# A change to a kernel

A Trainium2 kernel in Tile for eight cores. Each change is traced through the code before it is run; then its result is given, and at the end why.

## The inputs

From the reference program:

~~~python
D_MODEL = 2048
BATCH = 1
SEQ = 1024
DEPTH = 1
GRID_W = 64
CTX_LEN = 256
N_MOD = 6
ATT_HEADS = 8
ATT_HEAD_DIM = 64
ATT_V_DIM = 2 * ATT_HEAD_DIM
QK_WIDTH = ATT_HEADS * 2 * ATT_HEAD_DIM
ATT_WIDTH = ATT_HEADS * ATT_V_DIM
Q_BLOCK = 128
ROPE_BASE = 10000.0
AXIS_ROT = ATT_HEAD_DIM // 2
POOL_WINDOWS = (2, 4, 8, 16)
POOL_GROUPS = len(POOL_WINDOWS)
POOL_WIDTH = D_MODEL // 4
POOL_GROUP_DIM = POOL_WIDTH // POOL_GROUPS
CONV_WIDTH = D_MODEL // 4
CONV_K = 3
MIX_WIDTH = ATT_WIDTH + POOL_WIDTH + CONV_WIDTH
IN_WIDTH = 2 * QK_WIDTH + ATT_WIDTH + POOL_WIDTH + 3 * CONV_WIDTH
SPLIT_POINTS = (QK_WIDTH, 2 * QK_WIDTH, 2 * QK_WIDTH + ATT_WIDTH,
                2 * QK_WIDTH + ATT_WIDTH + POOL_WIDTH,
                2 * QK_WIDTH + ATT_WIDTH + POOL_WIDTH + CONV_WIDTH,
                2 * QK_WIDTH + ATT_WIDTH + POOL_WIDTH + 2 * CONV_WIDTH)
N_EXPERTS = 16
EXPERT_FF = 1024
CAP_FACTOR = 2
EPS = 1e-6
kernel_name = 'hybrid_parallel_group_dit_block'
def setup_float32(seed: int = 0) -> dict:
    key = jax.random.key(0)
    ks = jax.random.split(key, 24)
    nrm = lambda k, s: jax.random.normal(k, s, jnp.float32)
    D, L = D_MODEL, DEPTH
    return {
        'x': nrm(ks[0], (BATCH, SEQ, D)),
        'c': nrm(ks[1], (BATCH, D)),
        'ctx': nrm(ks[2], (BATCH, CTX_LEN, D)),
        'c_ctx': nrm(ks[3], (D,)),
        'w_ada': nrm(ks[4], (L, D, N_MOD * D)) * (0.5 * D ** -0.5),
        'b_ada': nrm(ks[5], (L, N_MOD * D)) * 0.02,
        'norm1_g': 1.0 + 0.02 * nrm(ks[6], (L, D)),
        'norm2_g': 1.0 + 0.02 * nrm(ks[7], (L, D)),
        'w_in': nrm(ks[8], (L, D, IN_WIDTH)) * D ** -0.5,
        'w_out': nrm(ks[9], (L, MIX_WIDTH, D)) * MIX_WIDTH ** -0.5,
        'lambda_q1': 0.1 * nrm(ks[10], (L, ATT_HEAD_DIM)),
        'lambda_k1': 0.1 * nrm(ks[11], (L, ATT_HEAD_DIM)),
        'lambda_q2': 0.1 * nrm(ks[12], (L, ATT_HEAD_DIM)),
        'lambda_k2': 0.1 * nrm(ks[13], (L, ATT_HEAD_DIM)),
        'subln_g': 1.0 + 0.02 * nrm(ks[14], (L, ATT_V_DIM)),
        'pool_w': nrm(ks[15], (L, POOL_GROUPS, POOL_GROUP_DIM, POOL_GROUP_DIM)) * POOL_GROUP_DIM ** -0.5,
        'pool_scale': 1.0 + 0.1 * nrm(ks[16], (L, POOL_WIDTH)),
        'conv_w': nrm(ks[17], (L, CONV_K, CONV_WIDTH)) * CONV_K ** -0.5,
        'w_router': nrm(ks[18], (L, D, N_EXPERTS)) * D ** -0.5,
        'w_gate': nrm(ks[19], (L, N_EXPERTS, D, EXPERT_FF)) * D ** -0.5,
        'w_up': nrm(ks[20], (L, N_EXPERTS, D, EXPERT_FF)) * D ** -0.5,
        'w_down': nrm(ks[21], (L, N_EXPERTS, EXPERT_FF, D)) * EXPERT_FF ** -0.5,
        'final_g': 1.0 + 0.02 * nrm(ks[22], (D,)),
    }
def setup_float32(seed=0):
    import zlib
    import numpy as np
    out = dict(_drawn_inputs(seed))
    spreads = {}
    factors = {'norm1_g': 6.595,
     'norm2_g': 28.19,
     'lambda_q1': 200.0,
     'lambda_k1': 2.9,
     'lambda_q2': 47.152,
     'lambda_k2': 25.696,
     'subln_g': 174.259,
     'pool_scale': 22.465,
     'final_g': 22.914,
     'ctx': 2.851,
     'c_ctx': 4.211}
    for name, (base, spread) in spreads.items():
        noise = np.random.default_rng([zlib.crc32(name.encode()), seed]).standard_normal(out[name].shape)
        drawn = base * np.exp(spread * noise) if base else spread * noise
        out[name] = __import__('jax').numpy.asarray(drawn.astype(out[name].dtype))
    for name, factor in factors.items():
        out[name] = (out[name] * factor).astype(out[name].dtype)
    return out
def setup_inputs():
    return {k: jnp.asarray(v).astype(jnp.bfloat16) for k, v in setup_float32(0).items()}
~~~

## The kernel

This version passes the check below. Parts that the changes do not touch are left out, as marked.

~~~python
import numpy as np
import concourse.bass as bass
from concourse import mybir
from concourse.replica_groups import get_cc_xor_peer_info
BF = mybir.dt.bfloat16
F16 = mybir.dt.float16
F32 = mybir.dt.float32
U32 = mybir.dt.uint32
ACT = mybir.ActivationFunctionType
ALU = mybir.AluOpType
AX = mybir.AxisListType
ALL = ("core_a", "core_b", "hbm")
G8 = [list(range(8))]
MIXS = 1.0 / 32.0
HS = 1.0 / 64.0
EPS = 1e-6
# ... lines 17 to 69 left out
def kernel(tc, ins, outs):
    nc = tc.nc
    mm = nc.tensor.matmul
    tr = nc.tensor.transpose
    act = nc.scalar.activation
    V = nc.vector
    P = nc.gpsimd
# ... lines 77 to 88 left out
    def coll(*sends):
        outs_ = [o for o, _, _ in sends]
        with tc.collective(replica_groups=G8, shared_outs=outs_, sems=len(sends)) as cc:
            incs = []
            for sem, (o, i, kw) in zip(cc.sems, sends):
                incs.append(cc.remote_dma_broadcast_einops(o, i, remote_sem=sem, **kw))
            for sem, inc, (o, _, _) in zip(cc.sems, incs, sends):
                cc.wait_inc(sem, inc, acquire=[o])
            return list(cc.triggers)
    def behind(dma, *insts):
        for i in insts:
            tc.add_manual_dep(dma.ins, i.ins.name, mybir.DependencyInfo(
                mybir.DependencyClass.Sync, mybir.DependencyReason.DATA), reason="load order")
    def order(a, b):
        tc.add_manual_dep(a.ins, b.ins.name, mybir.DependencyInfo(
            mybir.DependencyClass.NoSync, mybir.DependencyReason.DATA), reason="issue order")
    pid = nc.sync.partition_id()
    from contextlib import ExitStack
    with ExitStack() as es:
        per = es.enter_context(tc.sbuf_pool(name="per", bufs=1))
        arena = es.enter_context(tc.sbuf_pool(name="arena", bufs=1))
        dr = es.enter_context(tc.tile_pool(name="dr", bufs=1, space=bass.MemoryType.DRAM))
        def at(kb, shape, dt, name):
            return arena.tile(shape, dt, name=name, offset=int(kb * 1024))
        import itertools
        uid = itertools.count()
        def stile(slot, name):
            return at(8 * slot, [128, 4096], BF, name)
        wslot = [9, 10, 11, 12, 13, 14, 0, 1]
        dma = nc.sync.dma_start
        xmy = per.tile([128, 2048], BF, name="xmy")
        dma(out=xmy[:], in_=ins["x"][0])
        ctxmy = at(168, [32, 2048], BF, "ctxmy")
        dma(out=ctxmy[:], in_=ins["ctx"][0])
        cvec = per.tile([32, 128], BF, name="cvec")
        dma(out=cvec[0:16, :], in_=ins["c"][0].rearrange("(k p) -> k p", p=128))
        dma(out=cvec[16:32, :], in_=ins["c_ctx"].rearrange("(k p) -> k p", p=128))
        f16c = per.tile([128, 7, 128], F16, name="f16c")
        dma(out=f16c[:], in_=f16_d[:, :, :])
        id16 = f16c[:, 0, :]
        ones16 = f16c[:, 6, :]
        wada = ins["w_ada"][0].rearrange("(k p) (j c) -> p k j c", p=128, j=6)
        ada = {}
        def load_ada(j):
            t = stile(9 + j, f"ada{j}")
            v = t[:].rearrange("p (k c) -> p k c", k=16)
            d = dma(out=v, in_=wada[:, :, j, bass.ds(pid * 256, 256)])
# ... lines 136 to 139 left out
        vecs = per.tile([128, 128], BF, name="vecs")
        dma(out=vecs[0:96, :], in_=ins["b_ada"][0].rearrange("(k p) -> k p", p=128))
        dma(out=vecs[96:112, :], in_=ins["norm1_g"][0].rearrange("(k p) -> k p", p=128))
        dma(out=vecs[112:128, :], in_=ins["norm2_g"][0].rearrange("(k p) -> k p", p=128))
        f32c = per.tile([128, 2, 128], F32, name="f32c")
        dma(out=f32c[:], in_=f32_d[:, :, :])
        id32 = f32c[:, 0, :]
        win = ins["w_in"][0].rearrange("(k p) c -> p k c", p=128)
        wqk = at(48, [128, 16, 256], BF, "wqk")
        wvpc = at(56, [128, 16, 448], BF, "wvpc")
        lamv = per.tile([1, 4, 64], BF, name="lamv")
        sublng = per.tile([128, 128], BF, name="sublng")
        csT = at(120, [128, 2, 1024], F32, "csT")
        band = per.tile([128, 5, 128], F16, name="band")
# ... lines 154 to 160 stand in the diff
        fgs = per.tile([128, 256], F32, name="fgs")
        def load_rest(first):
            ds = [dma(out=wvpc[:, :, 0:128], in_=win[:, :, bass.ds(pid * 128 + 2048, 128)]),
                  dma(out=csT[:], in_=cs_d[:, :, :]),
                  dma(out=wvpc[:, :, 128:256], in_=win[:, :, bass.ds((pid // 2) * 128 + 3072, 128)])]
            for i in range(3):
                ds.append(dma(out=wvpc[:, :, 256 + 64 * i:320 + 64 * i],
                              in_=win[:, :, bass.ds(pid * 64 + 3584 + 512 * i, 64)]))
            for i, nme in enumerate(("lambda_q1", "lambda_k1", "lambda_q2", "lambda_k2")):
                ds.append(dma(out=lamv[:, i, :], in_=ins[nme][:, :]))
            ds.append(dma(out=sublng[:], in_=ins["subln_g"][:, :].to_broadcast([128, 128])))
            ds.append(dma(out=band[:], in_=band_d[bass.ds(pid, 1), :, :, :].rearrange("o p b t -> p (o b) t")))
            ds.append(dma(out=poolw[:], in_=ins["pool_w"][0, 0]))
# ... lines 174 to 181 stand in the diff
                ds.append(load_ada(j))
            ds.append(dma(out=finalg[:], in_=ins["final_g"][:].unsqueeze(0)[:, bass.ds(pid * 256, 256)].to_broadcast([128, 256])))
            for d in ds:
# ... lines 185 to 191 stand in the diff
        Ka = [at(136.5 + 2.5 * m, [65, 1280], F16, f"Ka{m}") for m in range(2)]
        VP = at(141.5, [128, 10, 260], F16, "VP")
        nlam = per.tile([128, 1], F32, name="nlam")
        gsub = per.tile([128, 128], F32, name="gsub")
        ps1 = tc.psum_pool(name="ps1", bufs=8)
# ... lines 197 to 204 left out
        junk2 = at(152, [32, 2048], BF, "junk2")
        warm = per.tile([1, 2], F32, name="warm")
        V.memset(warm[:], 1.0)
        act(warm[:, 1:2], warm[:, 0:1], ACT.Square)
        V.memset(ss[:], 1.0)
        act(junk[:], xmy[:, 0:1024], ACT.Square, accum_out=ss[:, 0:1])
        V.scalar_tensor_tensor(xt0j[:], xmy[:, 1024:2048], 1.0, xmy[:, 1024:2048], ALU.mult, ALU.mult,
                               accum_out=ss[:, 2:3])
        V.tensor_tensor(ss[:, 0:1], ss[:, 0:1], ss[:, 2:3], ALU.add)
# ... lines 214 to 216 left out
        V.tensor_scalar(rs[:], ss[:, 0:1], 1.0 / 2048, EPS, ALU.mult, ALU.add)
        P.tensor_tensor(rs[:], rs[:], mhalf[:, 0:1], ALU.pow)
        act(junk2[:], ctxmy[:], ACT.Square, accum_out=ssc[:])
        V.tensor_scalar(rc_[:], ssc[:], 1.0 / 2048, EPS, ALU.mult, ALU.add)
        P.tensor_tensor(rc_[:], rc_[:], mhalf[0:32, 0:1], ALU.pow)
        csil = per.tile([32, 128], F16, name="csil")
        act(csil[:], cvec[:], ACT.Silu)
        pt = acc((128, 32), F16)
        tr(pt[:], csil[:], id16[0:32, 0:32])
        scT = per.tile([128, 32], F16, name="scT")
        V.tensor_copy(scT[:], pt[:])
# ... lines 228 to 232 left out
        for h in range(4):
            hs_ = slice(h * 512, (h + 1) * 512)
            V.tensor_scalar(xh[:, hs_], xmy[:, hs_], rs[:, 0:1], None, ALU.mult)
            act(ch[:, hs_], ctxmy[:, hs_], ACT.Copy, scale=rc_[:])
            pt = acc((128, 4, 160), F16)
            for k in range(4):
                kk = h * 4 + k
                ti = tr(pt[:, k, 0:128], xh[:, kk * 128:(kk + 1) * 128], id16)
# ... lines 241 to 257 left out
        pt = acc((128, 128), F32)
        order(tr(pt[:], vecf[:], id32), ti)
        vT = per.tile([128, 128], F32, name="vT")
# ... lines 261 to 265 left out
        with tc.collective(replica_groups=G8, shared_outs=[t[:] for t in xT] + [M01[:]], sems=5) as cc:
# ... lines 267 to 272 left out
            nm01 = cc.remote_dma_broadcast_einops(M01[:], m01[:], remote_sem=cc.sems[4], repeat="R p f -> S p R f")
# ... lines 274 to 288 left out
        v3 = lambda ap: ap.rearrange("p (r k) -> p r k", k=2)
# ... lines 290 to 316 left out
        def values(i):
            pv = acc((128, 128))
            for k in range(16):
                a = cT[:, k, i * 128:(i + 1) * 128] if i < 2 else xT[k // 4][:, i - 2, k % 4, 0:128]
                mm(pv[:], a, wvpc[:, k, 0:128], start=(k == 0), stop=(k == 15))
            act(VP[:, i, 0:128], pv[:], ACT.Copy)
        idb = per.tile([128, 128], BF, name="idb")
        V.tensor_copy(idb[:], id16)
# ... lines 325 to 328 left out
        for dst, off, src, sc in ((Ks, 256, pk, 1.0), (Qs, 0, pq, 0.125)):
            for th in range(2):
                raw16 = at((160, 161)[th], [128, 512], F16, f"rah{off}{th}")
                act(raw16[:], src[th][:], ACT.Copy, scale=sc)
# ... lines 333 to 335 left out
                mm(psw[:], swap16[:], raw16[:], start=True, stop=True)
# ... lines 337 to 340 left out
                (P if th == 0 else V).tensor_tensor(dst[:, off + th * 512:off + (th + 1) * 512], t1[:], t2[:], ALU.add)
        wpT = at(152, [128, 16, 128], BF, "wpT")
        def fold(h):
            pt = acc((128, 4, 128), BF)
            for k in range(4):
                tr(pt[:, k, :], wvpc[:, 4 * h + k, 128:256], idb[:])
            act(wpT[:, 4 * h:4 * h + 4, :], pt[:], ACT.Copy)
        def folded(h):
            pf = acc((128, 8, 64))
            for k in range(8):
                mm(pf[:, k, :], wpT[:, 8 * h + k, :], poolw[:], start=True, stop=True)
# ... lines 352 to 359 left out
        psA = tc.psum_pool(name="psA", bufs=2, reuse_waits="tile")
        ppA = psA.__enter__()
        def one(shape, dt=F32):
            return ppA.tile(list(shape), dt, name="sB", tag="sB")
        cvf = at(120, [128, 8, 192], F32, "cvf")
        nm = per.tile([128, 2, 8], F32, name="nm")
        def score_rows(i):
# ... lines 367 to 373 stand in the diff
            for m in range(2):
                pr = one([1, 512])
                for i in range(4):
                    tr(pr[:, i * 128:(i + 1) * 128], nm[:, m, qh * 4 + i:qh * 4 + i + 1], id32)
                act(Qa[m][64:65, qh * 512:(qh + 1) * 512], pr[:], ACT.Copy)
        pTs = {}
        def exp_unit(qh, m, k0, n, tile):
# ... lines 381 to 386 left out
            for a in range(n):
                mm(tile[:, a * 512:(a + 1) * 512], Ka[m][:, (k0 + a) * 128:(k0 + a + 1) * 128],
                   Qa[m][:, qh * 512:(qh + 1) * 512], start=True, stop=True)
            t, a0 = pTs[qh, m][k0]
            act(t[:, a0:a0 + n, :].rearrange("p a b -> p (a b)"), tile[:, 0:n * 512], ACT.Exp)
        onesb3 = per.tile([3, 128], BF, name="onesb3")
# ... lines 393 to 419 stand in the diff
            for k in range(16):
                mm(pv[:], xT[k // 4][:, i, k % 4, 0:128], wvpc[:, k, 192:448], start=(k == 0), stop=(k == 15))
            act(VP[:, 2 + i, 130:194], pv[:, 0:64], ACT.Copy)
            act(cvf[:, i, :], pv[:, 64:256], ACT.Copy)
            if i < 7:
                score_rows(i + 1)
            if i == 2:
                lp = per.tile([1, 2, 64], F32, name="lp")
                lv = lamv[:].rearrange("o (a b) c -> o a b c", a=2)
                order(V.tensor_tensor(lp[:], lv[:, :, 0, :], lv[:, :, 1, :], ALU.mult), lastr)
                ls = per.tile([1, 2], F32, name="ls")
                V.tensor_reduce(ls[:], lp[:], AX.X, ALU.add)
# ... lines 432 to 434 left out
                V.tensor_scalar(l1[:], l1[:], -(0.8 - 0.6), None, ALU.add)
# ... lines 436 to 438 left out
                pnl = one((128, 1))
                mm(pnl[:], ones1[:], l1[:], start=True, stop=True)
                V.tensor_copy(nlam[:], pnl[:])
                order(V.tensor_scalar(gsub[:], sublng[:], 0.8 * MIXS, None, ALU.mult), lastr)
# ... lines 443 to 449 stand in the diff
                max_rows(0)
            if i == 7:
# ... lines 452 to 457 stand in the diff
            seq = [(i, (0 if 0 < j < 7 else (1 if j == 0 else 2)) if i == j else (3 if i == j - 1 else 4))
                   for i in (j - 1, j, j + 1) if 0 <= i < 8]
            for n, (i, b) in enumerate(seq):
                mm(py[:, j, :], band[:, b, :], VP[:, 2 + i, 130:194], start=(n == 0), stop=(n == len(seq) - 1))
        run_units(8, 10)
        V.scalar_tensor_tensor(yc[:, :, 0:64], py[:], MIXS, pscale[:].unsqueeze(1).to_broadcast([128, 8, 64]),
# ... lines 464 to 468 left out
        for j in range(3):
            P.tensor_tensor(zj[:, j], z[:], convw[:, j, :].unsqueeze(1).to_broadcast([128, 8, 64]), ALU.mult)
        pcv = one((128, 8, 64))
        for i in range(8):
            seq = [(2, 0, i), (0, 1, i), (4, 2, i)]
            if i > 0:
                seq.append((3, 0, i - 1))
            if i < 7:
                seq.append((5, 2, i + 1))
            for n, (c, j, s) in enumerate(seq):
                mm(pcv[:, i, :], f16c[:, c, :], zj[:, j, s, :], start=(n == 0), stop=(n == len(seq) - 1))
        V.scalar_tensor_tensor(yc[:, :, 64:128], pcv[:], MIXS, cvf[:, :, 0:64], ALU.mult, ALU.mult)
        pt = one((128, 8, 128), F16)
        for i in range(8):
# ... lines 483 to 496 stand in the diff
        S2h = per.tile([128, 16], F16, name="S2h")
        V.tensor_copy(S2h[:], S2[:])
        wo = ins["w_out"][0]
        wot = []
        for i in range(4):
            t = stile(wslot[i], f"wo{i}")
            v = t[:].rearrange("p (k c) -> p k c", k=2)
            for b, base in enumerate((1024, 1536)):
                dwo = nc.sync.dma_start(out=v[64 * b:64 * b + 64],
                                  in_=wo[base + 128 * i:base + 128 * i + 128, :].rearrange("(k p) c -> p k c", p=64))
                behind(dwo, mkr)
            wot.append(v)
        for i in range(4):
# ... lines 510 to 512 left out
            wot.append(v)
        mixT0 = at(70, [128, 1024], F16, "mixT0")
        ahs = {}
        def attend(qh, new, fill=lambda: None):
            tv = at(120, [128, 4, 128], F32, f"tv{qh}")
            atn = at((122, 126)[qh], [128, 4, 128], F32, f"at{qh}")
            ah = at(124 + qh, [128, 4, 128], F16, f"ah{qh}")
            for j2 in range(2):
                jp = slice(2 * j2, 2 * j2 + 2)
                for m in range(2):
                    pT = pTs[qh, m]
                    po = new([128, 2, 129])
                    for j in range(2):
                        jj = j2 * 2 + j
                        for kt in range(10):
                            mm(po[:, j, :], pT[kt][0][:, pT[kt][1], jj * 128:(jj + 1) * 128], VP[:, kt, 0:129],
                               start=(kt == 0), stop=(kt == 9))
                    fill()
                    r = per.tile([128, 2], F32, name="r", bufs=2)
                    V.reciprocal(r[:], po[:, :, 128])
                    if m == 0:
                        V.tensor_scalar(r[:], r[:], ATS, None, ALU.mult)
                    else:
                        V.tensor_scalar(r[:], r[:], nlam[:], None, ALU.mult)
                    for j in range(2):
                        jj = j2 * 2 + j
                        if m == 0:
                            V.tensor_scalar(tv[:, jj, :], po[:, j, 0:128], r[:, j:j + 1], None, ALU.mult)
                        else:
                            V.scalar_tensor_tensor(atn[:, jj, :], po[:, j, 0:128], r[:, j:j + 1], tv[:, jj, :],
                                                   ALU.mult, ALU.add)
                V.tensor_scalar(atn[:, jp], atn[:, jp], float(2.0 ** 40), -float(2.0 ** 40), ALU.min, ALU.max)
                sv = per.tile([128, 2], F32, name="sv", bufs=2)
                for j in range(2):
                    V.scalar_tensor_tensor(tv[:, 2 * j2 + j, :], atn[:, 2 * j2 + j, :], 1.0, atn[:, 2 * j2 + j, :],
                                           ALU.mult, ALU.mult, accum_out=sv[:, j:j + 1])
                ok = per.tile([128, 2], F32, name="ok", bufs=2)
                V.tensor_scalar(ok[:], sv[:], float(2.0 ** 64), None, ALU.is_lt)
                V.tensor_scalar(sv[:], sv[:], 1.0 / 128, EPS * ATS * ATS, ALU.mult, ALU.add)
                P.tensor_tensor(sv[:], sv[:], mhalf[:, 0:2], ALU.pow)
                V.tensor_tensor(sv[:], sv[:], ok[:], ALU.mult)
                for j in range(2):
                    jj = j2 * 2 + j
                    V.scalar_tensor_tensor(ah[:, jj, :], atn[:, jj, :], sv[:, j:j + 1], gsub[:], ALU.mult, ALU.mult)
            ahs[qh] = ah
        def finish(qh, new):
            pt = new([128, 4, 128], F16)
            for j in range(4):
                tr(pt[:, j, :], ahs[qh][:, j, :], id16)
            act(mixT0[:, qh * 512:(qh + 1) * 512], pt[:].rearrange("p a b -> p (a b)"), ACT.Copy)
        more = iter(range(12, 16))
        def next_unit():
            u = next(more)
            run_units(u, u + 1)
        attend(0, one, next_unit)
        psA.__exit__(None, None, None)
        psB = tc.psum_pool(name="psB", bufs=2, reuse_waits="tile")
        ppB = psB.__enter__()
        flip = iter(range(1000))
# ... lines 572 to 589 stand in the diff
        tokrow = at(170, [128, 1024], F16, "tokrow")
        dma(out=tokrow[:], in_=tok_d[:, :].to_broadcast([128, 1024]))
        gi = iter(range(24))
        gu = {}
        dn = {}
        moe_loads = []
        def mtile():
            gn = next(gi)
            return stile(gslot[gn], f"moe{gn}")
        for e in range(2):
            for kq in range(4):
                for nme in ("w_gate", "w_up"):
                    v = mtile()[:].rearrange("p (k c) -> p k c", k=4)
                    moe_loads.append(dma(out=v, in_=ins[nme][0, e, kq * 512:(kq + 1) * 512, :].rearrange(
                        "(k p) c -> p k c", p=128)))
                    gu[e, kq, nme] = v
# ... lines 606 to 651 stand in the diff
        V.scalar_tensor_tensor(lg[:], pl[:], rs64[:], Bl[:], ALU.mult, ALU.add)
        nmx = per.tile([128, 1], F32, name="nmx")
        V.tensor_reduce(nmx[:], lg[:], AX.X, ALU.max, negate=True)
        aff = per.tile([128, 16], F32, name="aff")
        sume = per.tile([128, 1], F32, name="sume")
        act(aff[:], lg[:], ACT.Exp, bias=nmx[:], accum_out=sume[:])
# ... lines 658 to 663 stand in the diff
            d_ = slice(c0, c0 + cn)
            V.tensor_copy(a3[:, 0, d_], src[:])
            V.tensor_tensor(apf[:, 0, 0:cn], src[:], a3[:, 0, d_], ALU.subtract)
            V.tensor_copy(a3[:, 1, d_], apf[:, 0, 0:cn])
            V.tensor_tensor(apf[:, 1, 0:cn], apf[:, 0, 0:cn], a3[:, 1, d_], ALU.subtract)
            V.tensor_copy(a3[:, 2, d_], apf[:, 1, 0:cn])
        pr8 = ppB.tile([8, 3, 128], BF, name="po", tag="po")
        pa8 = ppB.tile([8, 3, 2, 128], BF, name="st", tag="st")
        for j in range(3):
            tr(pr8[:, j, :], a3[:, j, 16:17].to_broadcast([128, 8]), idb[:])
        ae = at(64, [8, 3, 3, 128], BF, "ae")
        act(ae[:, :, 2, :], pr8[:], ACT.Copy)
        for j in range(3):
            for e in range(2):
# ... lines 678 to 688 stand in the diff
            behind(d, mk)
        order(V.tensor_scalar(fgs[:], finalg[:], 1.0 / 32, None, ALU.mult), lastc)
        psB.__exit__(None, None, None)
        ps3 = es.enter_context(tc.psum_pool(name="ps3", bufs=8, reuse_waits="tile"))
        def acc3(shape=(128, 512), dt=F32):
            return ps3.tile(list(shape), dt, name="acc", tag="acc")
        rpv = rowp[:].rearrange("j r (e t) -> j r e t", e=3)
        rbc = at(144, [128, 2, 8, 128], F32, "rbc")
        afc = per.tile([128, 2, 8], F32, name="afc")
        iop = misc[:, 128:129]
        for e in range(2):
            for h in range(2):
                pb = acc3((128, 4, 128))
                mm(pb[:], onesb3[:], rpv[:, 4 * h:4 * h + 4, e, :], start=True, stop=True)
                if h == 0:
                    act(rbc[:, e, 4 * h:4 * h + 4, :], pb[:], ACT.Copy)
                else:
                    V.tensor_copy(rbc[:, e, 4 * h:4 * h + 4, :], pb[:])
            if e == 0:
                pac = acc3((128, 2, 8))
                for e2 in range(2):
                    for r in range(8):
                        mm(pac[:, e2, r:r + 1], rpv[:, r, e2, :], onesb3[:, 0:1], start=True, stop=True)
                V.tensor_copy(afc[:], pac[:])
        prs = [acc3((128, 4, 128)) for _ in range(2)]
        for h in range(2):
            mm(prs[h][:], onesb3[:], rpv[:, 4 * h:4 * h + 4, 2, :], start=True, stop=True)
        rbr = at(0, [128, 1024], F32, "rbr")
        for h in range(2):
            act(rbr[:, h * 512:(h + 1) * 512], prs[h][:].rearrange("p r t -> p (r t)"), ACT.Copy)
        oh = at(64, [128, 2, 1024], F16, "oh")
        gsel = per.tile([128, 2], F32, name="gsel")
        rsel = per.tile([128, 2], F32, name="rsel")
        dgs = []
        idx2 = per.tile([128, 2, 2], F32, name="idx2")
        idxu = per.tile([128, 2], U32, name="idxu")
        xg = []
        gats = []
        def rank(e):
            prk = [acc3() for _ in range(2)]
            for jt in ((1, 0, 2, 3, 4, 5, 7, 6) if e == 0 else range(8)):
                g = at((4, 6, 8, 10)[jt % 4], [128, 8, 128], F16, f"cmpg{e}{jt}")
                sc = afc[:, e, jt:jt + 1]
                E = V
                new = []
                if jt > 0:
                    new.append(E.tensor_scalar(g[:, 0:jt, :], rbc[:, e, 0:jt, :], sc, None, ALU.is_lt))
                if jt < 7:
                    new.append(E.tensor_scalar(g[:, jt + 1:8, :], rbc[:, e, jt + 1:8, :], sc, None, ALU.is_le))
                new.append(V.scalar_tensor_tensor(g[:, jt, :], misc[:, 0:128], sc, rbc[:, e, jt, :], ALU.mult, ALU.is_ge))
                for b in range(2):
                    mm(prk[b][:], ones16, g[:, 4 * b:4 * b + 4, :], start=(jt == (1 - e)), stop=(jt == (6 + e)))
                yield
            rk = at((14, 168)[e], [128, 1024], F16, f"rk{e}")
            for b in range(2):
                tj = at(12, [128, 1024], F16, f"tj{next(uid)}")
                V.scalar_tensor_tensor(tj[:, 0:512], prk[b][:], iop, tokrow[:, b * 512:(b + 1) * 512], ALU.is_equal,
                                       ALU.mult, accum_out=idx2[:, e, b:b + 1])
# ... lines 747 to 756 stand in the diff
                order(mk2, gat)
                for d in moe_loads[11:15]:
                    behind(d, mk2)
            xg.append(g_)
            tj = at(12, [128, 1024], F16, f"tj{next(uid)}")
            V.scalar_tensor_tensor(tj[:], rk[:], iop, rbr[:], ALU.is_equal, ALU.mult, accum_out=rsel[:, e:e + 1])
            dg = per.tile([128, 128], F16, name="dg", bufs=2)
            V.tensor_scalar(dg[:], id16, rsel[:, e:e + 1], None, ALU.mult)
            dgs.append(dg)
            tj = at(12, [128, 1024], F16, f"tj{next(uid)}")
            V.scalar_tensor_tensor(tj[:], rk[:], iop, rbc[:, e].rearrange("p r t -> p (r t)"),
                                   ALU.is_equal, ALU.mult, accum_out=gsel[:, e:e + 1])
            V.tensor_scalar(oh[:, e, :], rk[:], iop, None, ALU.is_equal)
        list(rank(0))
        ys = []
        hTs = []
        rank1 = rank(1)
        for e in range(2):
            xgT = at(120 + 4 * e, [128, 16, 128], F16, f"xgT{e}")
            for h in range(4):
                pt = acc3((128, 4, 128))
                for k in range(4):
                    kk = h * 4 + k
                    mm(pt[:, k, :], xg[e][:, kk // 8, (kk % 8) * 128:(kk % 8 + 1) * 128], dgs[e][:], start=True, stop=True)
                for k in range(4):
                    kk = h * 4 + k
                    if k % 2:
                        act(xgT[:, kk, :], pt[:, k, :], ACT.Identity, scale=G2[:, kk:kk + 1], bias=S2[:, kk:kk + 1])
                    else:
                        V.tensor_scalar(xgT[:, kk, :], pt[:, k, :], G2[:, kk:kk + 1], S2[:, kk:kk + 1], ALU.mult, ALU.add)
            pg = [acc3() for _ in range(2)]
            pu = [acc3() for _ in range(2)]
            for k in range(16):
                for b in range(2):
                    mm(pg[b][:], xgT[:, k, :], gu[e, k // 4, "w_gate"][:, k % 4, b * 512:(b + 1) * 512],
                       start=(k == 0), stop=(k == 15))
                for b in range(2):
                    mm(pu[b][:], xgT[:, k, :], gu[e, k // 4, "w_up"][:, k % 4, b * 512:(b + 1) * 512],
                       start=(k == 0), stop=(k == 15))
                if e == 0 and k < 9:
                    next(rank1, None)
            if e == 0:
                xr = at(68, [128, 8, 256], F16, "xr")
                oha = [at((16, 104)[a], [128, 8, 1024], F16, f"oha{a}") for a in range(2)]
                trigx = coll((xr[:], xs[:].rearrange("p (c f) -> p c f", c=8), dict(rearrange="R p S f -> S p R f")),
                             (oha[0][:], oh[:, 0, :], dict(repeat="R p f -> S p R f")))
                for e_ in range(2):
                    for fq in range(4):
                        v = mtile()[:].rearrange("p (k c) -> p k c", k=2)
                        moe_loads.append(dma(out=v, in_=ins["w_down"][0, e_, fq * 256:(fq + 1) * 256, :].rearrange(
                            "(k p) c -> p k c", p=128)))
                        dn[e_, fq] = v
                mk3 = P.memset(mark[:], 0.0)
                order(mk3, trigx[-1])
                order(mk3, gats[-1])
                for d in moe_loads[15:]:
                    behind(d, mk3)
            hs = at((132, 152)[e], [128, 1024], F16, f"hs{e}")
            for b in range(2):
                sg = at(160 + 2 * b, [128, 512], F32, f"sg{e}{b}")
                sgi = act(sg[:], pg[b][:], ACT.Silu)
                V.scalar_tensor_tensor(hs[:, b * 512:(b + 1) * 512], pu[b][:], HS, sg[:], ALU.mult, ALU.mult)
            pt = acc3((128, 8, 128), F16)
            for f in range(8):
                tr(pt[:, f, :], hs[:, f * 128:(f + 1) * 128], id16)
            hT = at((134, 156)[e], [128, 8, 128], F16, f"hT{e}")
            V.tensor_copy(hT[:], pt[:])
            hTs.append(hT)
        def down(e):
            hT = hTs[e]
            pd = [acc3() for _ in range(4)]
            for f in range(8):
                for c in range(4):
                    mm(pd[c][:], hT[:, f, :], dn[e, f // 2][:, f % 2, c * 512:(c + 1) * 512],
                       start=(f == 0), stop=(f == 7))
# ... lines 832 to 838 stand in the diff
        with tc.collective(replica_groups=G8, shared_outs=[t[:] for t in got], sems=3) as cc:
            def send(i, src, **kw):
                return cc.remote_dma_broadcast_einops(got[i][:], src, remote_sem=cc.sems[i], **kw)
            def recv(i, n):
                cc.wait_inc(cc.sems[i], n, acquire=[got[i][:]])
            n1 = send(1, oh[:, 1, :], repeat="R p f -> S p R f")
            n0 = send(0, down(0)[:], rearrange="R p S f -> S p R f")
            recv(1, n1)
            recv(0, n0)
            n2 = send(2, down(1)[:], rearrange="R p S f -> S p R f")
# ... lines 849 to 851 left out
        order(sqi, sgi)
        ags = [at((0, 72, 136, 56)[q], [128, 8, 258], F32, f"ag{q}") for q in range(4)]
        for q in range(4):
            P.memset(ags[q][:], 0.0)
        def to_first(q, fo):
            for arm in tc.SwitchCoreId([mybir.EngineType.Pool], n=128):
                rank = arm.logical % 8
                peer = get_cc_xor_peer_info(arm.logical, rank, node_id_4=arm.node_id_4)
                cc.remote_dma(ags[q][:, rank, :], fo[:], remote_sem=cc.sems[q], pid=peer.peer_pid,
# ... lines 861 to 867 left out
        def seq(i):
            eng = i.ins.engine
            if eng in last:
                order(i, last[eng])
            last[eng] = i
            return i
        def smm(*a, **k):
            seq(mm(*a, **k))
        def scatter(q, e):
# ... lines 877 to 879 left out
            if e == 0:
                smm(pz[:], id16, xr[:, 2 * q:2 * q + 2, :], start=True, stop=False)
# ... lines 882 to 886 left out
        def total(q):
# ... lines 888 to 891 left out
            jk = at(124 + q % 2, [128, 512], BF, f"jk{next(uid)}")
# ... lines 893 to 925 left out
~~~

## The check

Each version is built for the chip and then run in the instruction-level simulator with its race detector on. The run must end, and the outputs must be finite and agree with the reference within bounds. A version can fail by a data race, a semaphore race, a deadlock, NaN or inf, wrong values, a read of memory that it has not written, or a refusal by the build. The simulator fills memory that was never written with NaN and refuses most reads of bytes that still belong to an earlier tile. Tile gives a tile its slot at its first write; tiles of one tag take their slots in the order in which the code first writes them, while other ready work may be reordered; a deadlock over slots is found when the kernel is built.

## Change 1, to the kernel above

~~~diff
--- before.py
+++ after.py
@@ -154,7 +154,7 @@
         poolw = per.tile([128, 64], BF, name="poolw")
         pscale = per.tile([128, 64], BF, name="pscale")
         convw = per.tile([128, 3, 64], BF, name="convw")
-        brow = per.tile([1, 2, 256], BF, name="brow")
+        brow = per.tile([1, 256], BF, name="brow")
         wr = per.tile([128, 16, 16], BF, name="wr")
         misc = per.tile([128, 130], F32, name="misc")
         finalg = at(151, [128, 256], BF, "finalg")
@@ -174,8 +174,7 @@
             ds.append(dma(out=pscale[:], in_=ins["pool_scale"][:, :].to_broadcast([128, 64])))
             ds.append(dma(out=convw[:], in_=ins["conv_w"][:, :, :].to_broadcast([128, 3, 64])))
             bada = ins["b_ada"][:, :].rearrange("o (j c) -> o j c", j=6)
-            ds.append(dma(out=brow[:, 0, :], in_=bada[:, 2, bass.ds(pid * 256, 256)]))
-            ds.append(dma(out=brow[:, 1, :], in_=bada[:, 5, bass.ds(pid * 256, 256)]))
+            ds.append(dma(out=brow[:], in_=bada[:, 5, bass.ds(pid * 256, 256)]))
             ds.append(dma(out=wr[:], in_=ins["w_router"][0].rearrange("(k p) e -> p k e", p=128)))
             ds.append(dma(out=misc[:], in_=misc_d[:, :]))
             for j in range(2, 6):
@@ -185,7 +184,7 @@
                 behind(d, first)
         G2 = per.tile([128, 16], F32, name="G2")
         S2 = per.tile([128, 16], F32, name="S2")
-        MR = per.tile([128, 8, 2, 256], F16, name="MR")
+        MR = per.tile([128, 8, 256], F16, name="MR")
         Qs = at(128, [128, 1024], F16, "Qs")
         Ks = at(130, [128, 1280], F16, "Ks")
         Qa = [at(132.5 + 2 * m, [65, 1024], F16, f"Qa{m}") for m in range(2)]
@@ -367,7 +366,7 @@
             for m in range(2):
                 s = ppA.tile([128, 1536], F32, name="sA", tag="sA")
                 for c0, cn in ((0, 512), (512, 512), (1024, 256)):
-                    mm(s[:, c0:c0 + cn], Qs[m * 64:(m + 1) * 64, i * 128:(i + 1) * 128],
+                    mm(s[:, c0:c0 + cn], Qp[m * 64:(m + 1) * 64, i * 128:(i + 1) * 128],
                        Ks[m * 64:(m + 1) * 64, c0:c0 + cn], start=True, stop=True)
                 V.tensor_reduce(nm[:, m, i:i + 1], s[:, 0:1280], AX.X, ALU.max, negate=True)
         def max_rows(qh):
@@ -393,27 +392,31 @@
         V.memset(onesb3[:], 1.0)
         onesb = onesb3[0:1, :]
         def mod_rest():
-            mrow = per.tile([128, 2, 256], F16, name="mrow")
-            for a, j in enumerate((2, 5)):
+            mrow = per.tile([128, 256], F16, name="mrow")
+            for j in (5,):
                 pr = one((128, 256))
                 for k in range(16):
                     mm(pr[:], scT[:, k:k + 1].to_broadcast([128, 128]), ada[j][:, k, :], start=(k == 0), stop=False)
-                mm(pr[:], onesb[:], brow[:, a, :], start=False, stop=True)
-                act(mrow[:, a, :], pr[:], ACT.Copy)
-            pm2 = one((128, 4))
-            for a, j in enumerate((3, 4)):
+                mm(pr[:], onesb[:], brow[:], start=False, stop=True)
+                act(mrow[:], pr[:], ACT.Copy)
+            pm2 = one((128, 6))
+            for a, j in enumerate((2, 3, 4)):
                 for kk in range(2):
                     for k in range(16):
                         mm(pm2[:, a * 2 + kk:a * 2 + kk + 1], ada[j][:, k, kk * 128:(kk + 1) * 128], scT[:, k:k + 1],
                            start=(k == 0), stop=(k == 15))
-            m34 = per.tile([128, 4], F32, name="m34")
+            m34 = per.tile([128, 6], F32, name="m34")
             V.tensor_copy(m34[:], pm2[:])
-            M34 = per.tile([128, 8, 4], F32, name="M34")
+            M34 = per.tile([128, 8, 6], F32, name="M34")
             return mrow, m34, M34
         units = [(qh, m, g * 3, 3 if g < 3 else 1) for qh in range(2) for m in range(2) for g in range(4)]
         def run_units(lo, hi):
             for u in units[lo:hi]:
                 exp_unit(*u, ppA.tile([128, 1536], F32, name="sA", tag="sA"))
+        Qp = at(150, [128, 1024], F16, "Qp")
+        qv = Qs[:].rearrange("p (r h t) -> p h r t", r=8, h=2)
+        V.tensor_copy(Qp[:].rearrange("p (h r t) -> p h r t", h=2, r=8), qv)
+        xmyT = per.tile([128, 16, 128], BF, name="xmyT")
         score_rows(0)
         for i in range(8):
             pv = one((128, 256))
@@ -443,7 +446,7 @@
             if i == 1:
                 for m in range(2):
                     V.tensor_copy(Ka[m][0:64, :], Ks[m * 64:(m + 1) * 64, :])
-                    V.tensor_copy(Qa[m][0:64, :], Qs[m * 64:(m + 1) * 64, :])
+                    V.tensor_copy(Qa[m][0:64, :], Qp[m * 64:(m + 1) * 64, :])
                     V.memset(Ka[m][64:65, :], 1.0)
             if i == 3:
                 mrow, m34, M34 = mod_rest()
@@ -452,6 +455,11 @@
                 max_rows(1)
             if i >= 4:
                 run_units(2 * (i - 4), 2 * (i - 4) + 2)
+                pt = one((128, 4, 128), BF)
+                for k in range(4):
+                    kk = 4 * (i - 4) + k
+                    tr(pt[:, k, :], xmy[:, kk * 128:(kk + 1) * 128], idb[:])
+                V.tensor_copy(xmyT[:, 4 * (i - 4):4 * (i - 4) + 4, :], pt[:])
         yc = at(56, [128, 8, 128], F16, "yc")
         py = one((128, 8, 64))
         for j in range(8):
@@ -483,14 +491,18 @@
             tr(pt[:, i, :], yc[:, i, :], id16)
         mixT1 = at(126, [128, 1024], F16, "mixT1")
         V.tensor_copy(mixT1[:].rearrange("p (i t) -> p i t", i=8), pt[:])
-        mixR = [at((149, 147)[a], [128, 8, 128], F16, f"mixR{a}") for a in range(2)]
+        mixR1 = at(147, [128, 8, 128], F16, "mixR1")
+        mixH = [at(149 + h, [128, 8, 64], F16, f"mixH{h}") for h in range(2)]
         mkw = dict(rearrange="R p (S t) -> S p R t")
         coll((M34[:], m34[:], dict(repeat="R p f -> S p R f")),
-             (MR[:], mrow[:], dict(repeat="R p a f -> S p R a f")),
-             (mixR[1][:], mixT1[:], mkw))
-        M3v = M34[:].rearrange("p r (j kk) -> p r j kk", j=2)
-        V.tensor_tensor(v3(S2[:]), M3v[:, :, 0, :], v3(vT[:, 48:64]), ALU.add)
-        V.tensor_tensor(v3(G2[:]), M3v[:, :, 1, :], v3(vT[:, 64:80]), ALU.add)
+             (MR[:], mrow[:], dict(repeat="R p f -> S p R f")),
+             (mixR1[:], mixT1[:], mkw))
+        M3v = M34[:].rearrange("p r (j kk) -> p r j kk", j=3)
+        MRc = per.tile([128, 16], F32, name="MRc")
+        V.tensor_tensor(v3(MRc[:]), M3v[:, :, 0, :], v3(vT[:, 32:48]), ALU.add)
+        V.tensor_scalar(MRc[:], MRc[:], HS / MIXS, None, ALU.mult)
+        V.tensor_tensor(v3(S2[:]), M3v[:, :, 1, :], v3(vT[:, 48:64]), ALU.add)
+        V.tensor_tensor(v3(G2[:]), M3v[:, :, 2, :], v3(vT[:, 64:80]), ALU.add)
         V.scalar_tensor_tensor(G2[:], G2[:], 1.0, vT[:, 112:128], ALU.add, ALU.mult)
         wrG = per.tile([128, 16, 16], F16, name="wrG")
         V.tensor_tensor(wrG[:], wr[:], G2[:].unsqueeze(2).to_broadcast([128, 16, 16]), ALU.mult)
@@ -572,18 +584,29 @@
         def oneB(sh, dt=F32):
             tag = ("po", "st")[next(flip) % 2]
             return ppB.tile(list(sh), dt, name=tag, tag=tag)
-        pw = [ppB.tile([128, 512], F32, name=f"pw{c}", tag="pw", bufs=4) for c in range(4)]
-        todo = [(i, k, c) for i in range(4) for k in range(2) for c in range(4)]
-        def fill(n=4):
-            for i, k, c in todo[0:n]:
-                mm(pw[c][:], mixR[1][:, 2 * i + k, :], wot[i][:, k, c * 512:(c + 1) * 512],
-                   start=(i == 0 and k == 0), stop=False)
+        pw = [ppB.tile([128, 4, 128], F32, name=f"pw{c}", tag="pw", bufs=4) for c in range(4)]
+        todo = [(ct, i, k) for ct in range(16) for i in range(4) for k in range(2)]
+        def fill(n):
+            for ct, i, k in todo[0:n]:
+                mm(pw[ct // 4][:, ct % 4, :], wot[i][:, k, ct * 128:(ct + 1) * 128], mixR1[:, 2 * i + k, :],
+                   start=(ct % 4 == 0 and i == 0 and k == 0), stop=False)
             del todo[0:n]
-        attend(1, oneB, fill)
-        finish(0, oneB)
-        fill(32)
-        finish(1, oneB)
-        trigs0 = coll((mixR[0][:], mixT0[:], mkw))
+        def swap_half(h):
+            finish(h, oneB)
+            return coll((mixH[h][:], mixT0[:, h * 512:(h + 1) * 512], mkw))
+        def att_half(h, c):
+            for j in range(4):
+                ct = 4 * c + j
+                for i in range(4):
+                    for k in range(2):
+                        mm(pw[c][:, j, h * 64:(h + 1) * 64], wot[4 + i][:, k, ct * 128:(ct + 1) * 128],
+                           mixH[h][:, 2 * i + k, :], start=False, stop=(h == 1 and j == 3 and i == 3 and k == 1))
+        steps = iter((lambda: fill(12), lambda: (swap_half(0), fill(8)), lambda: fill(8), lambda: fill(8)))
+        attend(1, oneB, lambda: next(steps)())
+        fill(128)
+        trigs0 = swap_half(1)
+        for c in range(4):
+            att_half(0, c)
         mk0 = P.memset(mark[:], 0.0)
         order(mk0, trigs0[-1])
         gslot = [2, 3, 4, 7, 19, 20] + wslot[0:4] + [5, 6] + wslot[4:6] + [4, 7] + wslot[0:2] + wslot[6:8] + wslot[2:4] + [5, 6]
@@ -606,46 +629,28 @@
         for d in moe_loads[6:9]:
             behind(d, mk0)
         xs = at(128, [128, 2048], F16, "xs")
-        xrT = at(140, [128, 16, 128], F16, "xrT")
-        ssq = per.tile([128, 4], F32, name="ssq")
+        xsT = at(140, [128, 16, 128], F16, "xsT")
+        sqT = at(136, [128, 16, 128], BF, "sqT")
         pB = ppB.tile([128, 16], F32, name="st", tag="st")
         for k in range(16):
             mm(pB[:], S2h[:, k:k + 1].to_broadcast([128, 128]), wr[:, k, :], start=(k == 0), stop=(k == 15))
         Bl = per.tile([128, 16], F32, name="Bl")
         act(Bl[:], pB[:], ACT.Copy)
         pl = ppB.tile([128, 16], F32, name="po", tag="po")
-        def flip_in(c):
-            pt = ppB.tile([128, 4, 128], F16, name="st", tag="st")
-            for k in range(4):
-                kk = c * 4 + k
-                tr(pt[:, k, :], xs[:, kk * 128:(kk + 1) * 128], id16)
-            act(xrT[:, c * 4:c * 4 + 4, :], pt[:], ACT.Copy)
-        def logits(c):
-            for k in range(4):
-                kk = c * 4 + k
-                mm(pl[:], xrT[:, kk, :], wrG[:, kk, :], start=(kk == 0), stop=(kk == 15))
+        pss = ppB.tile([128, 1], F32, name="st", tag="st")
         for c in range(4):
-            cs_ = slice(c * 512, (c + 1) * 512)
-            for i in range(4):
-                for k in range(2):
-                    mm(pw[c][:], mixR[0][:, 2 * i + k, :], wot[4 + i][:, k, cs_], start=False,
-                       stop=(i == 3 and k == 1))
-            mx = at(136 + 2 * (c % 2), [128, 512], F32, f"mx{next(uid)}")
-            V.scalar_tensor_tensor(mx[:].rearrange("p (a b) -> p a b", a=2), pw[c][:].rearrange("p (a b) -> p a b", a=2),
-                                   HS / MIXS, MR[:, 2 * c:2 * c + 2, 0, :], ALU.mult, ALU.mult)
-            V.tensor_tensor(xs[:, cs_], mx[:], xmy[:, cs_], ALU.add)
-            jk = at(132 + c % 2, [128, 512], BF, f"jk{next(uid)}")
-            act(jk[:], xs[:, cs_], ACT.Square, accum_out=ssq[:, c:c + 1])
-            if c >= 1:
-                flip_in(c - 1)
-            if c >= 2:
-                logits(c - 2)
-        flip_in(3)
-        logits(2)
-        logits(3)
+            att_half(1, c)
+            for j in range(4):
+                ct = 4 * c + j
+                V.scalar_tensor_tensor(xsT[:, ct, :], pw[c][:, j, :], MRc[:, ct:ct + 1], xmyT[:, ct, :],
+                                       ALU.mult, ALU.add)
+            act(sqT[:, 4 * c:4 * c + 4, :], xsT[:, 4 * c:4 * c + 4, :], ACT.Square)
+        for ct in range(16):
+            mm(pl[:], xsT[:, ct, :], wrG[:, ct, :], start=(ct == 0), stop=(ct == 15))
+        for ct in range(16):
+            mm(pss[:], sqT[:, ct, :], ones16[:, 0:1], start=(ct == 0), stop=(ct == 15))
         rs2 = per.tile([128, 1], F32, name="rs2")
-        V.tensor_reduce(rs2[:], ssq[:], AX.X, ALU.add)
-        V.tensor_scalar(rs2[:], rs2[:], 1.0 / 2048, EPS * HS * HS, ALU.mult, ALU.add)
+        V.tensor_scalar(rs2[:], pss[:], 1.0 / 2048, EPS * HS * HS, ALU.mult, ALU.add)
         P.tensor_tensor(rs2[:], rs2[:], mhalf[:, 0:1], ALU.pow)
         rs64 = rs2
         lg = per.tile([128, 16], F32, name="lg")
@@ -658,6 +663,11 @@
         V.reciprocal(sume[:], sume[:])
         V.tensor_scalar(aff[:], aff[:], sume[:], None, ALU.mult)
         dbg("dbg_aff", aff[:], F32)
+        for c in range(4):
+            pt = ppB.tile([128, 4, 128], F16, name=f"xp{c}", tag="pw", bufs=4)
+            for j in range(4):
+                tr(pt[:, j, :], xsT[:, 4 * c + j, :], id16)
+            act(xs[:, c * 512:(c + 1) * 512], pt[:].rearrange("p a b -> p (a b)"), ACT.Copy)
         apf = per.tile([128, 2, 16], F32, name="apf")
         a3 = per.tile([128, 3, 17], BF, name="a3")
         for src, c0, cn in ((rs2, 16, 1), (aff, 0, 16)):
@@ -678,11 +688,10 @@
                 tr(pa8[:, j, e, :], a3[:, j, 0:16].rearrange("p (s e) -> p e s", e=2)[:, e, :], idb[:])
         lastc = V.tensor_copy(ae[:, :, 0:2, :], pa8[:])
         rowp = at(120, [3, 8, 384], BF, "rowp")
-        halls = [dr.tile([8, 128, 1024], F16, name=f"hall{h}") for h in range(2)]
+        hall = dr.tile([8, 128, 2048], F16, name="hall")
         hkw = dict(repeat="R p f -> S R p f")
-        trigs = coll((halls[0][:], xs[:, 0:1024], hkw),
-                     (rowp[:], ae[:].rearrange("s j e t -> s j (e t)"), dict(rearrange="R S j f -> S j R f")),
-                     (halls[1][:], xs[:, 1024:2048], hkw))
+        trigs = coll((rowp[:], ae[:].rearrange("s j e t -> s j (e t)"), dict(rearrange="R S j f -> S j R f")),
+                     (hall[:], xs[:], hkw))
         mk = P.memset(mark[:], 0.0)
         order(mk, trigs[-1])
         for d in moe_loads[9:11]:
@@ -747,10 +756,9 @@
                 act(rk[:, b * 512:(b + 1) * 512], prk[b][:], ACT.Copy)
             idxi = V.tensor_tensor(idxu[:, e:e + 1], idx2[:, e, 0:1], idx2[:, e, 1:2], ALU.add)
             g_ = at((140, 136)[e], [128, 2, 1024], F16, f"xg{e}")
-            for h in range(2):
-                gat = P.indirect_dma_start(out=g_[:, h, :], out_offset=None,
-                                           in_=halls[h][:].rearrange("r p f -> (r p) f"),
-                                           in_offset=bass.IndirectOffsetOnAxis(ap=idxu[:, e:e + 1], axis=0))
+            gat = P.indirect_dma_start(out=g_[:].rearrange("p h f -> p (h f)"), out_offset=None,
+                                       in_=hall[:].rearrange("r p f -> (r p) f"),
+                                       in_offset=bass.IndirectOffsetOnAxis(ap=idxu[:, e:e + 1], axis=0))
             gats.append(gat)
             if e == 0:
                 mk2 = P.memset(mark[:], 0.0)
@@ -832,7 +840,7 @@
             y = at(128 + 4 * e, [128, 8, 256], F16, f"ys{e}")
             for c in range(4):
                 V.scalar_tensor_tensor(y[:, 2 * c:2 * c + 2, :], pd[c][:].rearrange("p (a b) -> p a b", a=2),
-                                       gsel[:, e:e + 1], MR[:, 2 * c:2 * c + 2, 1, :], ALU.mult, ALU.mult)
+                                       gsel[:, e:e + 1], MR[:, 2 * c:2 * c + 2, :], ALU.mult, ALU.mult)
             return y
         yr = [at(32 + 4 * e, [128, 8, 256], F16, f"yr{e}") for e in range(2)]
         got = [yr[0], oha[1], yr[1]]
~~~

### Trace

1. Hunks in order.
 - `brow` shrinks to [1,256]; one bias DMA goes.
 - `MR` becomes [128,8,256].
 - `score_rows` takes `Qp` instead of `Qs`.
 - `mod_rest` leaves j=2 out of the row form and puts it into `pm2`/`m34`/`M34`, now 6 columns. `Qp` is placed by `at(150, [128, 1024], F16, "Qp")` and copied from `Qs`; `xmyT` is added in `per`.
 - The `Qa` copy reads `Qp`.
 - Four `one((128, 4, 128), BF)` transposes fill `xmyT`.
 - `mixR` becomes `mixR1` at 147 and `mixH` at 149 and 150; `MRc` is new.
 - `pw` becomes [128,4,128], holding transposed output; new `fill`, `swap_half`, `att_half`.
 - The residual and logits work on `xsT` at 140 and `sqT` at 136; `pss` uses tag st.
 - `xp{c}` tiles use tag pw and rebuild `xs`.
 - `hall` is one DRAM tile; one gather per expert; `down` indexes the smaller `MR`.

2. `brow`, `MR`, `mod_rest`. The bias for j=5 is still `bada[:, 5, ...]`. The six columns are a*2+kk for a=0..2, and `M3v` splits them with j=3, so index 0 is j=2, 1 is j=3, 2 is j=4. The bias for chunk 2 is `vT[:, 32:48]`, in step with 48:64 for chunk 3. `pm2` groups run one after another in one bank, each `start` landing only after the previous column is complete, and nothing accumulates onto a finished column again. Values agree.

3. Token order of `Qp`. Column h*512 + r*64 + t holds token r*128 + h*64 + t. In `coll((mixH[h][:], mixT0[:, h * 512:(h + 1) * 512], mkw))`, the half has 512 columns, S=8 and t=64, so core S receives tokens h*64..h*64+63 of its own 128. `att_half` writes columns `h * 64:(h + 1) * 64` of each 128. `nm`, `Qa` and the score rows all follow the permuted order. Layout closes.

4. Bytes of `Qp`. It has 1024 F16 elements, 2048 bytes per partition, so it spans 150 KiB to 152 KiB of the arena. Who else lives there? An unchanged line says `finalg = at(151, [128, 256], BF, "finalg")`: 512 bytes, 151 to 151.5 KiB, all 128 partitions. These bytes lie inside `Qp`. The earlier layout had mixR[0] at 149, 2 KiB, ending exactly at 151, so it never touched `finalg`.

5. Are the two lifetimes disjoint? `finalg` is written in `load_rest` by `ds.append(dma(out=finalg[:], ...))`, after the loads of `ada` 2 to 5, and each load is held only by `behind(d, first)`. The call of `load_rest` is in left-out lines. It must precede `mod_rest`, which uses `ada[5]`, and also `values`/`fold`, which use `wvpc`; the rope lines before `Qp` use `csT`, loaded by the same function, to make `Qs`. So `finalg`'s write is traced before the `Qp` copy. The read is `order(V.tensor_scalar(fgs[:], finalg[:], 1.0 / 32, None, ALU.mult), lastc)`, with `lastc` the copy of `pa8` into `ae`, after the softmax. No other printed read of `finalg` exists. Its lifetime covers the whole life of `Qp`.

6. What follows for the slots? The first write of `Qp` needs bytes 151..151.5, which `finalg` holds until its last accessor, the `fgs` instruction. That instruction is placed behind `lastc`. `lastc` needs `pa8`, then `a3`, then `aff`, then `lg`, then `pl`, then `xsT`, then `pw`, then `mixH`, then the attention output, then `pTs`, then `Qa`, then `Qp`. So `Qp` waits for `fgs` and `fgs` waits for `Qp`: a closed cycle over arena space.

7. Could the scheduler place `Qp` first and load `finalg` afterwards? Then the DMA would wait for the release of `Qp`, and no cycle would exist. The load of `finalg` sits on the Sync queue after `csT` and the `ada` loads, needing only `first`. `Qp` needs `Qs`, which needs `csT` from that same list plus the projections and the exchange. The `ada` 2..5 slots are 11 to 14, at 88 to 120 KiB; printed lines show no tile there that must be live until after `Qp`. The load traced earlier is therefore expected to take its bytes first. If the space were instead handed over without waiting, `fgs` would read bytes taken by `Qp` and later by `mixH[1]`; either way no correct run follows.

8. `mixH[1]` at 150..151 and `mixH[0]` at 149..150: the last reads of `Qp` are the `Qa` copies at i == 1 and `score_rows(7)`, long before these. `mixH[1]` ends at 151 and does not touch `finalg`. No fault there.

9. PSUM groups in `pw`. [128,4,128] F32 is 2048 bytes, one bank. `start` is true for ct%4==0, i=0, k=0 only. The Trainium skill's PSUM page says `first_mm` clears the bits of the whole bank in the written quadrants and a matmul without it overwrites where the bit is clear. ct=1's first write thus overwrites, then accumulates. `fill` counts: 12 + 8 + 8 + 8 = 36, then `fill(128)` drains the remaining 92 of 128 before any `att_half`. `att_half(0)` and `att_half(1)` add onto set bits. Bank total: po 2, st 2, pw 4 = 8. Sound.

10. Pool tags after it. `pB` st, `pl` po, `pss` st: two slots each. `xp{c}` takes pw slot c after the four `scalar_tensor_tensor` reads of `pw[c]`, which depend on nothing of `xp`. `ppA` tag sB for the new transposes: each is copied straight to `xmyT`, so it releases. No cycle.

11. Operands. `xmyT` transposes are BF in, BF out, with `idb`; `xp` are F16 throughout with `id16`. `sqT` BF against `ones16` F16 pairs two 16-bit types, as the `scT` F16 and `ada` BF lines do; neither is fp32. `MRc[:, ct:ct + 1]` is an F32 [128,1] scalar. Only `pw` is a PSUM tensor input in the residual. Legal. Whether the printed `xmy` already carries the HS scale when transposed at i=4..7 is decided in left-out lines.

12. Space and gather. `xsT` 140..144 and `sqT` 136..140 follow `Ka`/`VP`, whose last reads are in `attend(1)`. `xg0` at 140 follows `xp`'s reads of `xsT`. `per` gains 4 KiB of `xmyT`, loses 4 KiB of `MR`. `hall` rows are 2048 wide and `g_` is 2*1024: widths match.

13. Weighing: one fault, certain in its bytes: `Qp` 150..152 over the long-lived `finalg` at 151. The first write of `Qp` should find its space held by a tile whose release lies behind `Qp` itself, so the forecast is a deadlock over space, found at the build. A read of foreign bytes at `fgs` is the lesser alternative.

Verdict before the run: it deadlocks (chance of passing: 7 in 100).

### Result

The version deadlocked.

~~~text
concourse.bass_interp.DeadlockException: Deadlock detected!
Tile Qp_756 (needed by I-757, InstTensorCopy from kernel.py::418) is waiting for a slot of tag 'offset=153600 bytes=2048 bufs=1 align_bytes=32' of pool 'arena' (bufs=1); live tiles on the bytes of that tag's free slots: finalg_135.
Tile wo6_1356 (needed by I-1357, InstDMACopy from kernel.py::524) is waiting for a slot of tag 'offset=0 bytes=8192 bufs=1 align_bytes=32' of pool 'arena' (bufs=1); live tiles on the bytes of that tag's free slots: xT0_182.
Tile wo7_1358 (needed by I-1359, InstDMACopy from kernel.py::524) is waiting for a slot of tag 'offset=8192 bytes=8192 bufs=1 align_bytes=32' of pool 'arena' (bufs=1); live tiles on the bytes of that tag's free slots: xT0_182, xT1_183.
Tile moe0_1926 (needed by I-1927, InstDMACopy from kernel.py::626) is waiting for a slot of tag 'offset=16384 bytes=8192 bufs=1 align_bytes=32' of pool 'arena' (bufs=1); live tiles on the bytes of that tag's free slots: xT1_183, xT2_184.
Tile moe1_1928 (needed by I-1929, InstDMACopy from kernel.py::626) is waiting for a slot of tag 'offset=24576 bytes=8192 bufs=1 align_bytes=32' of pool 'arena' (bufs=1); live tiles on the bytes of that tag's free slots: xT2_184, xT3_185.
Tile moe2_1930 (needed by I-1931, InstDMACopy from kernel.py::626) is waiting for a slot of tag 'offset=32768 bytes=8192 bufs=1 align_bytes=32' of pool 'arena' (bufs=1); live tiles on the bytes of that tag's free slots: xT3_185.
If tiles on the same bytes must be live at the same time, give one of them other bytes, for example with offset= or a larger ring window.
Core 0, ins I-760, InstMatmult from kernel.py::369 deadlocked waiting for instruction I-757, InstTensorCopy from kernel.py::418 to complete in instruction I-760
Core 0, ins I-761, InstMatmult from kernel.py::369 deadlocked waiting for instruction I-757, InstTensorCopy from kernel.py::418 to complete in instruction I-761
[cut]
~~~

## Trying a fix

Steps 4 to 6 found it: Qp_756, at offset=153600 bytes=2048 (150 to 152 KiB), waits for finalg_135, at 151 KiB. The wo6, wo7 and moe waits follow from it. finalg must leave the arena; per can take its 512 bytes, because brow and mrow each shrink by that much.

~~~diff
--- before.py
+++ after.py
@@ -158,5 +158,5 @@
         wr = per.tile([128, 16, 16], BF, name="wr")
         misc = per.tile([128, 130], F32, name="misc")
-        finalg = at(151, [128, 256], BF, "finalg")
+        finalg = per.tile([128, 256], BF, name="finalg")
         fgs = per.tile([128, 256], F32, name="fgs")
         def load_rest(first):
~~~

Qp then meets no tile whose release depends on Qp. In per, MR gives back 4096 bytes, which xmyT takes; brow and mrow give back 1024, against 512 for finalg and under 200 for MRc, m34 and M34, so the total should not grow. The risk is a second fault hidden so far: values, if xmy is scaled in a left-out line after its transposes, or the new pw accumulation over half columns. Chance of passing: 70 in 100.

The patched version passed the check.

The run confirms that `finalg` was all that kept the build from finishing, and the scale of `xmy` and the half-column sums that the forecast feared pass the check's bounds. The patched version was not run on a chip. The patch cures the fault for the check, adds no order and gives up no part of the change, only 512 bytes of `per`. `Qp` could instead start at 149 KiB, since the printed tiles on those bytes, `mixH` and `rbc`, come later; left-out lines may place others there.

## Why change 1 failed

The rule comes from the message: tiles on the same bytes that must be live at the same time need other bytes. Before the change nothing that `finalg` waits for needed its bytes: `mixR[0]`, 2 KiB at 149, ended at 151, and `rbc`, which covers 144 to 152 KiB, is first written after the `fgs` line.

On a chip. The build stops while the instructions are being ordered, so no program exists and nothing reaches a chip.

The trace in hindsight. Steps 4 to 6 decided it, and they hold. Steps 5 and 7 rested on left-out lines for where `load_rest` is called and on an expected load order; the message settles it, since `finalg` was the live tile. Tile keeps the first writes of overlapping tiles placed by offset in program order, so `Qp` could not go ahead of a `finalg` written earlier in the code.

Step 7 is false where it says that `mixH[1]` would later take the bytes that `fgs` reads: `mixH[1]` ends at 151 KiB, where `finalg` begins, as step 8 says.

Step 12 is false where it puts the last reads of `Ka` in `attend(1)`: the last score units, 12 to 15, run through `next_unit` inside `attend(0, one, next_unit)`, and of the two only `VP` is read in `attend(1)`. It also leaves out that `sqT` at 136 shares 136 to 136.5 KiB with `Qa[1]`, whose last reads are in those same units. None of these slips bears on the fault.

Step 11 left open whether `xmy` already carries the scale when it is transposed. The patched version leaves those lines alone and its values pass.

To carry over. When a tile is added at a fixed arena offset, compute its end in bytes and compare it with every fixed tile whose last read comes later. A tile on those bytes that is first written earlier in the code, and whose last use depends on the new one, closes a cycle.
